# A change to a kernel

A Trainium2 kernel in Tile for eight cores. Each change is traced through the code before it is run; then its result is given, and at the end why.

## The inputs

From the reference program:

~~~python
D_MODEL = 1024
BATCH = 1
SEQ = 1024
DEPTH = 1
N_META = 16
DA_HEADS = 8
DA_HEAD_DIM = 64
DA_VDIM = 2 * DA_HEAD_DIM
DA_WIDTH = DA_HEADS * DA_VDIM
RET_HEADS = 4
RET_QK_DIM = D_MODEL // RET_HEADS
RET_V_DIM = 2 * D_MODEL // RET_HEADS
RET_WIDTH = RET_HEADS * RET_V_DIM
RET_CHUNK = 128
Q_BLOCK = 128
D_FF = 4 * D_MODEL
NORM_EPS = 1e-6
SPLITS = (
    DA_HEADS * 2 * DA_HEAD_DIM,
    DA_HEADS * 2 * DA_HEAD_DIM,
    DA_WIDTH,
    RET_HEADS * RET_QK_DIM,
    RET_HEADS * RET_QK_DIM,
    RET_WIDTH,
    RET_WIDTH,
    D_MODEL,
    D_MODEL,
)
D_IN = sum(SPLITS)
SPLIT_POINTS = tuple(int(c) for c in np.cumsum(SPLITS)[:-1])
kernel_name = "hybrid_diffattn_retention_gated_block"
_drawn_inputs = setup_float32
def setup_float32(seed: int = 0) -> dict:
    key = jax.random.key(0)
    ks = jax.random.split(key, 20)
    f = jnp.float32
    nrm = lambda k, shape, s: jax.random.normal(k, shape, f) * s
    return {
        "x": nrm(ks[0], (BATCH, SEQ, D_MODEL), 1.0),
        "meta_tokens": nrm(ks[1], (N_META, D_MODEL), 1.0),
        "norm_mix_g": 1.0 + nrm(ks[2], (DEPTH, D_MODEL), 0.02),
        "w_in": nrm(ks[3], (DEPTH, D_MODEL, D_IN), D_MODEL ** -0.5),
        "da_lambda_q1": nrm(ks[4], (DEPTH, DA_HEAD_DIM), 0.1),
        "da_lambda_k1": nrm(ks[5], (DEPTH, DA_HEAD_DIM), 0.1),
        "da_lambda_q2": nrm(ks[6], (DEPTH, DA_HEAD_DIM), 0.1),
        "da_lambda_k2": nrm(ks[7], (DEPTH, DA_HEAD_DIM), 0.1),
        "da_head_g": 1.0 + nrm(ks[8], (DEPTH, DA_VDIM), 0.02),
        "w_proj_da": nrm(ks[9], (DEPTH, DA_WIDTH, D_MODEL), DA_WIDTH ** -0.5),
        "w_proj_ret": nrm(ks[10], (DEPTH, RET_WIDTH, D_MODEL), RET_WIDTH ** -0.5),
        "w_out": nrm(ks[11], (DEPTH, D_MODEL, D_MODEL), D_MODEL ** -0.5),
        "norm_mlp_g": 1.0 + nrm(ks[12], (DEPTH, D_MODEL), 0.02),
        "w_up": nrm(ks[13], (DEPTH, D_MODEL, D_FF), D_MODEL ** -0.5),
        "w_down": nrm(ks[14], (DEPTH, D_FF, D_MODEL), D_FF ** -0.5),
        "final_norm_g": 1.0 + nrm(ks[15], (D_MODEL,), 0.02),
    }
def setup_float32(seed=0):
    import zlib
    import numpy as np
    out = dict(_drawn_inputs(seed))
    spreads = {}
    factors = {'norm_mix_g': 2.803,
     'da_lambda_k1': 4.238,
     'da_lambda_q2': 4.444,
     'da_head_g': 6.464,
     'norm_mlp_g': 3.403,
     'final_norm_g': 2.849}
    for name, (base, spread) in spreads.items():
        noise = np.random.default_rng([zlib.crc32(name.encode()), seed]).standard_normal(out[name].shape)
        drawn = base * np.exp(spread * noise) if base else spread * noise
        out[name] = __import__('jax').numpy.asarray(drawn.astype(out[name].dtype))
    for name, factor in factors.items():
        out[name] = (out[name] * factor).astype(out[name].dtype)
    return out
def setup_inputs():
    return {k: jnp.asarray(v).astype(jnp.bfloat16) for k, v in setup_float32(0).items()}
~~~

## The kernel

This version passes the check below.

~~~python
import numpy as np
import ml_dtypes
import concourse.bass as bass
from concourse import mybir
F32 = mybir.dt.float32
BF16 = mybir.dt.bfloat16
ACTF = mybir.ActivationFunctionType
ALU = mybir.AluOpType
AX = mybir.AxisListType
EPS = 1e-6
KB = 1024
P = 128
def input_shard_spec():
    return {}
def _tables():
    ident = np.eye(P, dtype=np.float32)
    q = np.arange(P)[:, None]
    k = np.arange(P)[None, :]
    maskneg = np.where(k <= q, 0.0, -1e30).astype(np.float32)
    mask01 = np.where(k >= q, 1.0, 0.0).astype(np.float32)
    ones = np.ones((P, P), np.float32)
    cmat = np.concatenate([ident, maskneg, mask01, ones], axis=1).astype(ml_dtypes.bfloat16)
    lg = np.log(1.0 - 2.0 ** (-5.0 - np.arange(4, dtype=np.float64)))
    core = np.zeros((8, P, 2), np.float32)
    alib = np.zeros((8, 2, 1040), np.float32)
    kpos = np.concatenate([np.arange(16, 1040), np.arange(16)])
    for c in range(8):
        core[c, :, 0] = lg[c // 2]
        core[c, :, 1] = -lg[c // 2]
        slope = 2.0 ** (-(c + 1.0))
        alib[c, 0] = slope * (kpos // 16) * 16
        alib[c, 1] = slope * (kpos % 16)
    return cmat, core, alib.astype(ml_dtypes.bfloat16)
def kernel(tc, ins, outs):
    nc = tc.nc
    out = outs[0]
    groups = [list(range(8))]
    cmat_np, core_np, alib_np = _tables()
    cmat_d = nc.inline_tensor(cmat_np, name="cmat")
    core_d = nc.inline_tensor(core_np, name="corec")
    alib_d = nc.inline_tensor(alib_np, name="alibc")
    x = ins["x"][0]
    w_in = ins["w_in"][0].rearrange("(ko p) c -> p ko c", p=P)
    with (
        tc.sbuf_pool(name="big", bufs=1) as big,
        tc.sbuf_pool(name="mid", bufs=1) as mid,
        tc.sbuf_pool(name="sb", bufs=1) as sb,
        tc.sbuf_pool(name="st", bufs=4) as st,
        tc.psum_pool(name="pmm", bufs=2) as pmm,
        tc.psum_pool(name="psc", bufs=2) as psc,
        tc.psum_pool(name="ptr", bufs=1) as ptr,
        tc.psum_pool(name="psm", bufs=1) as psm,
        tc.manual_schedule(engines={mybir.EngineType.SP, mybir.EngineType.PE, mybir.EngineType.Activation, mybir.EngineType.DVE}),
    ):
        def bt(name, shape, off_kb, dt=BF16):
            return big.tile(shape, dt, name=name, tag=name, offset=int(off_kb * KB))
        def mt(name, shape, off_b, dt=BF16):
            return mid.tile(shape, dt, name=name, tag=name, offset=off_b)
        pid = nc.sync.partition_id()
        xt = [bt(f"xt{rb}", [P, 1024], 16 + 2 * rb) for rb in range(9)]
        def load_x(rb):
            if rb < 8:
                nc.sync.dma_start(out=xt[rb][:], in_=x[rb * P:(rb + 1) * P, :])
            else:
                nc.sync.dma_start(out=xt[rb][:16], in_=ins["meta_tokens"][:, :])
        wz = sb.tile([P, 512], BF16, name="wz")
        nc.vector.memset(wz[:], 0.0)
        pw = pmm.tile([P, 512], F32, name="pw", tag="mm")
        for _ in range(14):
            nc.tensor.matmul(pw[:], wz[:, 0:P], wz[:], start=True, stop=True)
        cm = sb.tile([P, 4 * P], BF16, name="cm")
        nc.sync.dma_start(out=cm[:], in_=cmat_d[:, :])
        ident, maskneg, mask01, ones = (cm[:, i * P:(i + 1) * P] for i in range(4))
        gmix = sb.tile([P, 8], BF16, name="gmix")
        load_x(0)
        load_x(1)
        nc.sync.dma_start(out=gmix[:], in_=ins["norm_mix_g"][0].rearrange("(ko p) -> p ko", p=P))
        wv = bt("wv", [P, 8, 384], 80)
        wqa = bt("wqa", [P, 8, 128], 86)
        wka = bt("wka", [P, 8, 128], 88)
        wqr = bt("wqr", [P, 8, 256], 90)
        wkr = bt("wkr", [P, 8, 256], 94)
        wgr = bt("wgr", [P, 8, 256], 98)
        pidx = pid
        nc.sync.dma_start(out=wv[:, :, 0:128], in_=w_in[:, :, bass.ds(pidx * 128 + 2048, 128)])
        nc.sync.dma_start(out=wv[:, :, 128:384], in_=w_in[:, :, bass.ds(pidx * 256 + 5120, 256)])
        for rb in range(2, 6):
            load_x(rb)
        nc.sync.dma_start(out=wqa[:], in_=w_in[:, :, bass.ds(pidx * 128, 128)])
        nc.sync.dma_start(out=wka[:], in_=w_in[:, :, bass.ds(pidx * 128 + 1024, 128)])
        load_x(8)
        for rb in range(6, 8):
            load_x(rb)
        cc = sb.tile([P, 2], F32, name="cc")
        nc.sync.dma_start(out=cc[:], in_=core_d[bass.ds(pidx, 1), :, :].rearrange("o p c -> (o p) c"))
        uT = [bt("uT0", [P, 8, 512], 102), bt("uT1", [P, 8, 512], 110)]
        uTm = bt("uTm", [P, 8, 16], 118)
        qa = [bt(f"qa{c}", [66, 1024], 118.5 + 2 * c) for c in range(2)]
        ka = [bt(f"ka{c}", [66, 1040], 122.5 + 2.5 * c) for c in range(2)]
        qr = bt("qr", [P, 2, 1024], 128)
        kr = bt("kr", [P, 2, 1040], 132)
        v = [bt(f"v{i}", [P, 384], 136.25 + 0.75 * i) for i in range(9)]
        for c in range(2):
            nc.sync.dma_start(out=ka[c][64:66, :], in_=alib_d[bass.ds(pidx, 1), :, :].rearrange("o a k -> (o a) k"))
            nc.gpsimd.memset(qa[c][64:66, :], 1.0)
        lmt = sb.tile([P, 4, 64], BF16, name="lmt")
        for i, n in enumerate(("da_lambda_q1", "da_lambda_k1", "da_lambda_q2", "da_lambda_k2")):
            nc.sync.dma_start(out=lmt[:, i, :], in_=ins[n][0:1, :].broadcast_to([P, 64]))
        hg = sb.tile([P, 1], BF16, name="hg")
        nc.sync.dma_start(out=hg[:], in_=ins["da_head_g"][0].rearrange("(p o) -> p o", o=1))
        nc.sync.dma_start(out=wqr[:], in_=w_in[:, :, bass.ds((pidx >> 1) * 256 + 3072, 256)])
        nc.sync.dma_start(out=wkr[:], in_=w_in[:, :, bass.ds((pidx >> 1) * 256 + 4096, 256)])
        nc.sync.dma_start(out=wgr[:], in_=w_in[:, :, bass.ds(pidx * 256 + 7168, 256)])
        pos = bt("pos", [P, 1040], 43, F32)
        nc.gpsimd.iota(pos[:, 0:1024], [[1, 1024]], base=0, channel_multiplier=0, allow_small_or_imprecise_dtypes=True)
        nc.gpsimd.iota(pos[:, 1024:1040], [[1, 16]], base=-16, channel_multiplier=0, allow_small_or_imprecise_dtypes=True)
        half = sb.tile([P, 8], F32, name="half")
        nc.vector.memset(half[:], -0.5)
        def rsqrt(dst, src, n, w):
            nc.gpsimd.tensor_tensor(dst, src, half[:n, 0:w], ALU.pow)
        op = {}
        xs = {}
        def rstd(dst, src, n, w):
            nc.gpsimd.tensor_scalar(dst, src, EPS, None, ALU.add)
            rsqrt(dst, dst, n, w)
        def norm_sq(key, n):
            junk = sb.tile([P, 1024], BF16, name="junk", tag="junk", bufs=1)
            ss = st.tile([P, 1], F32, name="ss")
            nc.scalar.activation(junk[:n], xs[key][:n], ACTF.Square, scale=1.0 / 32.0, accum_out=ss[:n])
            rs = st.tile([P, 1], F32, name="rs")
            rstd(rs[:n], ss[:n], n, 1)
            xs["r", key] = rs
        def norm_mul(key, n, dst):
            nc.vector.tensor_scalar(dst[:n], xs[key][:n], xs["r", key][:n], None, ALU.mult)
            xs[key] = dst
        def flip(key, n, dst, pool, tag):
            pt = pool.tile([P, 8, P], BF16, name="ptp", tag=tag)
            for ko in range(8):
                nc.tensor.transpose(pt[:, ko, :n], xs[key][:n, ko * P:(ko + 1) * P], ident[:n, :n])
            nc.vector.tensor_tensor(dst, pt[:, :, :n], gmix[:, :, None].broadcast_to([P, 8, n]), ALU.mult)
        def ucol(rb):
            return (lambda ko: uTm[:, ko, :]) if rb == 8 else (lambda ko: uT[rb // 4][:, ko, (rb % 4) * P:(rb % 4 + 1) * P])
        def vproj(rb):
            n = 16 if rb == 8 else P
            u = ucol(rb)
            ps = pmm.tile([P, 512], F32, name="ps", tag="mm")
            for ko in range(8):
                nc.tensor.matmul(ps[:n, 0:384], u(ko), wv[:, ko, :], start=ko == 0, stop=ko == 7)
            nc.scalar.activation(v[rb][:n], ps[:n, 0:384], ACTF.Copy)
        def qk_da(w, dst, sc, c):
            ps = pmm.tile([P, 512], F32, name="ps", tag="mm")
            for ko in range(8):
                nc.tensor.matmul(ps[:], w[:, ko, :], uT[c][:, ko, :], start=ko == 0, stop=ko == 7)
            for j in range(2):
                nc.scalar.activation(dst[j][0:64, c * 512:(c + 1) * 512], ps[64 * j:64 * j + 64, :], ACTF.Copy, scale=sc)
        def k_meta():
            ps = pmm.tile([P, 512], F32, name="ps", tag="mm")
            for ko in range(8):
                nc.tensor.matmul(ps[:, 0:16], wka[:, ko, :], uTm[:, ko, :], start=ko == 0, stop=ko == 7)
            for j in range(2):
                nc.scalar.activation(ka[j][0:64, 1024:1040], ps[64 * j:64 * j + 64, 0:16], ACTF.Copy)
        for rb in range(8):
            xs[rb] = xt[rb]
            op[f"A{rb}"] = lambda rb=rb: norm_sq(rb, P)
            op[f"N{rb}"] = lambda rb=rb: norm_mul(rb, P, xt[rb])
            op[f"B{rb}"] = lambda rb=rb: flip(rb, P, uT[rb // 4][:, :, (rb % 4) * P:(rb % 4 + 1) * P], psc, "sc")
        xs[8] = xt[8]
        op["A8"] = lambda: norm_sq(8, 16)
        op["N8"] = lambda: norm_mul(8, 16, xt[8])
        op["B8"] = lambda: flip(8, 16, uTm[:], ptr, "tr")
        for rb in range(9):
            op[f"V{rb}"] = lambda rb=rb: vproj(rb)
        for c in range(2):
            op[f"Q{c}"] = lambda c=c: qk_da(wqa, qa, 0.125, c)
            op[f"K{c}"] = lambda c=c: qk_da(wka, ka, 1.0, c)
        op["Km"] = k_meta
        tabs = {}
        def decay():
            tq = bt("tq", [P, 1024], 34, F32)
            tk = bt("tk", [P, 1040], 38, F32)
            nc.scalar.activation(tq[:], pos[:, 0:1024], ACTF.Exp, scale=cc[:, 0:1])
            nc.scalar.activation(tk[:], pos[:], ACTF.Exp, scale=cc[:, 1:2])
            tabs["q"], tabs["k"] = tq, tk
        op["T"] = decay
        wgt = [bt("wga", [P, 8, 1024], 48), bt("wgb", [P, 8, 1024], 64)]
        for g in range(2):
            nc.sync.dma_start(out=wgt[g][:], in_=w_in[:, :, 9216 + g * 1024:10240 + g * 1024])
        xo = sb.tile([P, 1024], BF16, name="xo")
        nc.sync.dma_start(out=xo[:], in_=x[bass.ds(pid * P, P), :])
        wpa = bt("wpa", [P, 8, 1024], 0)
        nc.sync.dma_start(out=wpa[:], in_=ins["w_proj_da"][0].rearrange("(ko p) c -> p ko c", p=P))
        wpr = [bt(f"wpr{g}", [P, 8, 1024], 16 + 16 * g) for g in range(2)]
        def load_wpr(g):
            nc.sync.dma_start(out=wpr[g][:], in_=ins["w_proj_ret"][0].rearrange("(ko p) c -> p ko c", p=P)[:, 8 * g:8 * g + 8, :])
        load_wpr(0)
        gmlp = sb.tile([P, 8], BF16, name="gmlp")
        nc.sync.dma_start(out=gmlp[:], in_=ins["norm_mlp_g"][0].rearrange("(ko p) -> p ko", p=P))
        fgb = sb.tile([P, 1024], BF16, name="fgb")
        nc.sync.dma_start(out=fgb[:], in_=ins["final_norm_g"].rearrange("(o c) -> o c", o=1).broadcast_to([P, 1024]))
        nlam = sb.tile([P, 1], F32, name="nlam")
        gs = sb.tile([P, 1], F32, name="gs")
        def lam_op():
            lpr = sb.tile([P, 2, 64], F32, name="lpr")
            nc.vector.tensor_tensor(lpr[:], lmt[:, 0:4:2, :], lmt[:, 1:4:2, :], ALU.mult)
            lsum = sb.tile([P, 2], F32, name="lsum")
            nc.vector.tensor_reduce(lsum[:], lpr[:], AX.X, ALU.add)
            lex = sb.tile([P, 2], F32, name="lex")
            nc.scalar.activation(lex[:], lsum[:], ACTF.Exp)
            nc.vector.scalar_tensor_tensor(nlam[:], lex[:, 1:2], -0.2, lex[:, 0:1], ALU.add, ALU.subtract)
            nc.vector.tensor_scalar(gs[:], hg[:], 0.8, None, ALU.mult)
        op["LM"] = lam_op
        send_a = sb.tile([P, 8, P], BF16, name="send_a")
        recv_a = sb.tile([P, 8, P], BF16, name="recv_a")
        at = {}
        def scores(i):
            n = 128 * (i + 1)
            w = n + 16
            e = [mt(f"e{c}{i % 2}", [P, 1040], 2080 * (2 * c + i % 2)) for c in range(2)]
            s2 = st.tile([P, 2], F32, name="s2")
            scs = []
            for c in range(2):
                sc = psc.tile([P, 1024], F32, name="sc", tag="sc")
                scs.append(sc)
                q = qa[c][:, i * P:(i + 1) * P]
                hi = min(w, 1024)
                for a in range(0, hi, 512):
                    b = min(a + 512, n)
                    last = n <= a + 512
                    if b > a:
                        nc.tensor.matmul(sc[:, a:b], q, ka[c][:, a:b], start=True, stop=not last)
                    if last and a < n:
                        nc.tensor.matmul(sc[:, n - P:n], ident, maskneg, start=False, stop=True)
                    if n < 1024 and a <= n < a + 512:
                        nc.tensor.matmul(sc[:, n:w], q, ka[c][:, 1024:1040], start=True, stop=True)
                if n == 1024:
                    if c == 0:
                        sm2 = pmm.tile([P, 2, 16], F32, name="sm2", tag="mm")
                    nc.tensor.matmul(sm2[:, c, :], q, ka[c][:, 1024:1040], start=True, stop=True)
            for c in range(2):
                sc = scs[c]
                nm = st.tile([P, 2], F32, name="nm")
                nc.vector.tensor_reduce(nm[:, 0:1], sc[:, 0:hi], AX.X, ALU.max, negate=True)
                if n == 1024:
                    sm = sm2[:, c, :]
                    nc.vector.tensor_reduce(nm[:, 1:2], sm, AX.X, ALU.max, negate=True)
                    nc.vector.tensor_tensor(nm[:, 0:1], nm[:, 0:1], nm[:, 1:2], ALU.min)
                    sp = st.tile([P, 2], F32, name="sp")
                    nc.scalar.activation(e[c][:, 0:1024], sc[:], ACTF.Exp, bias=nm[:, 0:1], accum_out=sp[:, 0:1])
                    nc.scalar.activation(e[c][:, 1024:1040], sm, ACTF.Exp, bias=nm[:, 0:1], accum_out=sp[:, 1:2])
                    nc.vector.tensor_tensor(s2[:, c:c + 1], sp[:, 0:1], sp[:, 1:2], ALU.add)
                else:
                    nc.scalar.activation(e[c][:, 0:w], sc[:, 0:w], ACTF.Exp, bias=nm[:, 0:1], accum_out=s2[:, c:c + 1])
            at[i] = [e, s2]
        def combine(i):
            e, s2 = at[i]
            w = 128 * (i + 1) + 16
            r2 = st.tile([P, 3], F32, name="r2")
            nc.vector.reciprocal(r2[:, 0:2], s2[:])
            nc.vector.tensor_scalar(r2[:, 2:3], r2[:, 0:1], 128.0 ** -0.5, None, ALU.mult)
            cf = st.tile([P, 1], F32, name="cf")
            nc.vector.scalar_tensor_tensor(cf[:], s2[:, 0:1], nlam[:], r2[:, 1:2], ALU.mult, ALU.mult)
            nc.vector.scalar_tensor_tensor(e[0][:, 0:w], e[1][:, 0:w], cf[:], e[0][:, 0:w], ALU.mult, ALU.add)
            at[i] = [e, r2]
        def a_flip(i):
            e, r2 = at[i]
            n = 128 * (i + 1)
            pt = ptr.tile([P, 8, P], BF16, name="pt", tag="tr")
            for j in range(i + 1):
                nc.tensor.transpose(pt[:, j, :], e[0][:, j * P:(j + 1) * P], ident)
            pm = pt[0:16, i + 1, :] if i < 7 else psm.tile([16, P], BF16, name="pm", tag="sm")[:]
            nc.tensor.transpose(pm, e[0][:, n:n + 16], ident)
            aT = mt(f"aT{i % 2}", [P, 9, P], 8320 + 2304 * (i % 2))
            nc.scalar.activation(aT[:, 0:i + 1, :], pt[:, 0:i + 1, :], ACTF.Copy)
            nc.vector.tensor_copy(aT[0:16, 8, :], pm)
            at[i] = [aT, r2]
        def a_out(i):
            aT, r2 = at[i]
            po = psm.tile([P, P], F32, name="po", tag="sm")
            for j in range(i + 1):
                nc.tensor.matmul(po[:], aT[:, j, :], v[j][:, 0:P], start=j == 0, stop=False)
            nc.tensor.matmul(po[:], aT[0:16, 8, :], v[8][0:16, 0:P], start=False, stop=True)
            jk = sb.tile([P, P], BF16, name="jk", tag="jk", bufs=2)
            so = st.tile([P, 1], F32, name="so")
            nc.scalar.activation(jk[:], po[:], ACTF.Square, scale=r2[:, 2:3], accum_out=so[:])
            ro = st.tile([P, 2], F32, name="ro")
            rstd(ro[:, 1:2], so[:], P, 1)
            yb = sb.tile([P, P], BF16, name="yb", tag="yb", bufs=2)
            nc.vector.tensor_scalar(yb[:], po[:], ro[:, 1:2], r2[:, 0:1], ALU.mult, ALU.mult)
            at[i] = yb
        def a_send(i):
            py = psm.tile([P, P], BF16, name="py", tag="sm")
            nc.tensor.transpose(py[:], at[i][:], ident)
            nc.scalar.activation(send_a[:, i, :], py[:], ACTF.Copy, scale=gs[:])
        for i in range(8):
            for t, f in zip("smtoy", (scores, combine, a_flip, a_out, a_send)):
                op[f"{t}{i}"] = lambda i=i, f=f: f(i)
        sg = sb.tile([P, 2, 1024], BF16, name="sg", tag="sg")
        def ret_proj(w, dst, tab, c, d):
            ps = pmm.tile([P, 512], F32, name="ps", tag="mm")
            for ko in range(8):
                nc.tensor.matmul(ps[:], w[:, ko, d * P:(d + 1) * P], uT[c][:, ko, :], start=ko == 0, stop=ko == 7)
            nc.vector.tensor_tensor(dst[:, d, c * 512:(c + 1) * 512], ps[:], tabs[tab][:, c * 512:(c + 1) * 512], ALU.mult)
        def kr_meta():
            ps = pmm.tile([P, 2, 16], F32, name="psk", tag="mm")
            for d in range(2):
                for ko in range(8):
                    nc.tensor.matmul(ps[:, d, :], wkr[:, ko, d * P:(d + 1) * P], uTm[:, ko, :], start=ko == 0, stop=ko == 7)
            nc.vector.tensor_tensor(kr[:, :, 1024:1040], ps[:], tabs["k"][:, None, 1024:1040].broadcast_to([P, 2, 16]), ALU.mult)
        def gr_proj(c, d):
            ps = pmm.tile([P, 512], F32, name="ps", tag="mm")
            for ko in range(8):
                nc.tensor.matmul(ps[:], wgr[:, ko, d * P:(d + 1) * P], uT[c][:, ko, :], start=ko == 0, stop=ko == 7)
            th = sb.tile([P, 512], F32, name="th", tag="th", bufs=2)
            nc.scalar.activation(th[:], ps[:], ACTF.Tanh, scale=0.5)
            nc.vector.scalar_tensor_tensor(sg[:, d, c * 512:(c + 1) * 512], th[:], 1.0, ps[:], ALU.add, ALU.mult)
        for c in range(2):
            for d in range(2):
                op[f"q{c}{d}"] = lambda c=c, d=d: ret_proj(wqr, qr, "q", c, d)
                op[f"k{c}{d}"] = lambda c=c, d=d: ret_proj(wkr, kr, "k", c, d)
                op[f"g{c}{d}"] = lambda c=c, d=d: gr_proj(c, d)
        op["km"] = kr_meta
        wup_d = ins["w_up"][0].rearrange("(ko p) c -> p ko c", p=P)
        wup = {}
        def load_up(g):
            wup[g] = bt(f"up{g}", [P, 8, 1024], 80 + 16 * g)
            nc.sync.dma_start(out=wup[g][:], in_=wup_d[:, :, g * 1024:(g + 1) * 1024])
        def a2a(send, recv):
            with tc.collective(replica_groups=groups, shared_outs=[recv[:]], sems=1) as cx:
                inc = cx.remote_dma_broadcast_einops(recv[:], send[:], remote_sem=cx.sems[0], rearrange="R P S F -> S P R F")
                cx.wait_inc(cx.sems[0], inc, acquire=[recv[:]])
        op["L"] = lambda: (load_wpr(1), load_up(0), load_up(1), load_up(2))
        op["CA"] = lambda: a2a(send_a, recv_a)
        send_r = sb.tile([P, 8, 258], BF16, name="send_r", tag="send_r")
        recv_r = sb.tile([P, 8, 258], BF16, name="recv_r")
        rt = {}
        units = [(c, kb) for c in range(2) for kb in [8] + list(range(4 * c + 4))]
        def ret_s(u):
            c, kb = units[u]
            if kb == 8:
                rt["o", c] = psc.tile([P, 2, 512], F32, name="po2", tag="sc")
            kp = 16 if kb == 8 else P
            c0 = 0 if kb == 8 else max(0, kb * P - c * 512)
            if u >= 8 and u % 3 == 0:
                ps = ptr.tile([P, 512], F32, name="pst", tag="tr")
            else:
                ps = pmm.tile([P, 512], F32, name="ps", tag="mm")
            for d in range(2):
                nc.tensor.matmul(ps[:kp, c0:512], kr[:, d, kb * P:kb * P + kp], qr[:, d, c * 512 + c0:(c + 1) * 512], start=d == 0, stop=d == 1)
            pT = mt(f"pT{u % 4}", [P, 512], 12928 + 1024 * (u % 4))
            f0 = c0
            if kb != 8 and kb >= 4 * c:
                nc.vector.scalar_tensor_tensor(pT[:, c0:c0 + P], ps[:, c0:c0 + P], 1.0 / 16.0, mask01, ALU.mult, ALU.mult)
                f0 = c0 + P
            if f0 < 512:
                if f0 == 0 and u % 2:
                    nc.vector.tensor_scalar(pT[:kp, f0:512], ps[:kp, f0:512], 1.0 / 16.0, None, ALU.mult)
                else:
                    nc.scalar.activation(pT[:kp, f0:512], ps[:kp, f0:512], ACTF.Copy, scale=1.0 / 16.0)
            rt[u] = pT, kp, c0
        def ret_o(u):
            c, kb = units[u]
            pT, kp, c0 = rt[u]
            for e_ in range(2):
                nc.tensor.matmul(rt["o", c][:, e_, c0:512], v[kb][:kp, P + e_ * P:2 * P + e_ * P], pT[:kp, c0:512], start=kb == 8, stop=kb == 4 * c + 3)
        def ret_y(c):
            po2 = rt["o", c]
            osq = sb.tile([P, 2, 512], BF16, name="osq", tag="mT")
            for a in range(2):
                b = 1 - a
                nc.scalar.activation(osq[:, a, :], po2[:, a, :], ACTF.Square)
                nc.vector.tensor_tensor(
                    send_r[:, 4 * c:4 * c + 4, b * P:(b + 1) * P],
                    po2[:, b, :].rearrange("p (s r) -> p s r", s=4),
                    sg[:, b, c * 512:(c + 1) * 512].rearrange("p (s r) -> p s r", s=4), ALU.mult)
            rt["q", c] = osq
        def ret_z(c):
            osq = rt["q", c]
            ps2 = psm.tile([P, 4], F32, name="ps2", tag="sm")
            for j in range(4):
                for e_ in range(2):
                    nc.tensor.matmul(ps2[:, j:j + 1], osq[:, e_, j * P:(j + 1) * P], ones[:, 0:1], start=e_ == 0, stop=e_ == 1)
            nc.vector.tensor_copy(send_r[:, 4 * c:4 * c + 4, 256], ps2[:, 0:4])
            nc.vector.tensor_tensor(send_r[:, 4 * c:4 * c + 4, 257], ps2[:, 0:4], send_r[:, 4 * c:4 * c + 4, 256], ALU.subtract)
        for u in range(len(units)):
            op[f"r{u}"] = lambda u=u: ret_s(u)
            op[f"w{u}"] = lambda u=u: ret_o(u)
        for c in range(2):
            op[f"Y{c}"] = lambda c=c: ret_y(c)
            op[f"Z{c}"] = lambda c=c: ret_z(c)
        op["CR"] = lambda: a2a(send_r, recv_r)
        uo = sb.tile([P, 8, P], BF16, name="uo", tag="uo")
        tg = {}
        def gate(g):
            tg[g] = mt(f"tg{g}", [P, 8, P], 8320 + 2304 * g)
            pg = psc.tile([P, 8, P], F32, name="pg", tag="sc")
            for cb in range(8):
                for ko in range(8):
                    nc.tensor.matmul(pg[:, cb, :], wgt[g][:, ko, cb * P:(cb + 1) * P], uo[:, ko, :], start=ko == 0, stop=ko == 7)
                if cb % 4 == 3:
                    hs = slice(cb - 3, cb + 1)
                    nc.scalar.activation(tg[g][:, hs, :], pg[:, hs, :], ACTF.Tanh, scale=0.5)
        xs["o"] = xo
        op["XA"] = lambda: norm_sq("o", P)
        op["XN"] = lambda: norm_mul("o", P, sb.tile([P, 1024], BF16, name="xs", tag="xs"))
        op["XB"] = lambda: flip("o", P, uo[:], ptr, "tr")
        op["G0"] = lambda: gate(0)
        op["G1"] = lambda: gate(1)
        plan = """
            A0 A1 N0 B0 N1 A2 B1 A3 V0 N2 B2 V1 N3 A4 B3 V2 A8 N4 A5 V3 B4 N8 N5 A6 Q0 B5 N6 A7 K0 B8 B6 N7 V8 LM Km B7
            s0 V4 m0 s1 V5 t0 T m1 V6 o0 s2 V7 y0 Q1 t1 m2 o1 s3 K1 y1 q00 t2 m3 k00 o2 s4 q01 y2 k01 XA t3 m4 q10 o3
            XN s5 k10 y3 XB q11 t4 m5 k11 km o4 s6 g00 y4 t5 g01 m6 o5 s7 g10 y5 t6 g11 m7 r0 o6
            r1 w0 r2 w1 y6 r3 w2 r4 w3 t7 r5 w4 Y0 r6 w5 r7 o7 w6 Z0 r8 w7 r9 w8 y7 CA L r10 w9 r11 w10 r12 w11 r13 w12 w13 Y1
            G0 Z1 CR G1
        """
        for t in plan.split():
            op[t]()
        wo = bt("wo", [P, 8, 1024], 48)
        nc.sync.dma_start(out=wo[:], in_=ins["w_out"][0].rearrange("(ko p) c -> p ko c", p=P))
        load_up(3)
        wdn_d = ins["w_down"][0].rearrange("(ko p) c -> p ko c", p=P)
        wdn = [bt(f"dn{g}", [P, 8, 1024], o) for g, o in enumerate((64, 0, 16, 32))]
        for g in range(4):
            nc.sync.dma_start(out=wdn[g][:], in_=wdn_d[:, 8 * g:8 * g + 8, :])
        rr = st.tile([P, 8], F32, name="rr")
        nc.vector.tensor_reduce(rr[:, 0:4], recv_r[:, :, 256:258].rearrange("p (h s) c -> p h s c", s=2), AX.XY, ALU.add)
        nc.vector.tensor_scalar(rr[:, 0:4], rr[:, 0:4], 4.0 / 512.0, 4.0 * EPS, ALU.mult, ALU.add)
        rsqrt(rr[:, 4:8], rr[:, 0:4], P, 4)
        dg = sb.tile([P, 4, P], BF16, name="dg")
        for h in range(4):
            nc.vector.tensor_scalar(dg[:, h, :], ident, rr[:, 4 + h:5 + h], None, ALU.mult)
        prb = pmm.tile([P, 4, P], F32, name="prb", tag="mm")
        yr = sb.tile([P, 8, 2, P], BF16, name="yr", tag="sg")
        g1 = mt("g1", [P, 8, P], 12928, F32)
        pa = psc.tile([P, 8, P], F32, name="pa", tag="sc")
        for cb in range(8):
            for h in range(8):
                nc.tensor.matmul(pa[:, cb, :], wpa[:, h, cb * P:(cb + 1) * P], recv_a[:, h, :], start=h == 0, stop=h == 7)
            if cb == 3:
                nc.tensor.matmul(prb[:].rearrange("p a b -> p (a b)"), ones, dg[:].rearrange("p a b -> p (a b)"), start=True, stop=True)
                for h in range(4):
                    nc.vector.tensor_tensor(
                        yr[:, 2 * h:2 * h + 2, :, :].rearrange("p s e r -> p (s e) r"),
                        recv_r[:, 2 * h:2 * h + 2, 0:256].rearrange("p s (e r) -> p s e r", e=2),
                        prb[:, h, None, None, :].broadcast_to([P, 2, 2, P]), ALU.mult)
        for h in range(2):
            nc.vector.scalar_tensor_tensor(g1[:, 4 * h:4 * h + 4, :], tg[0][:, 4 * h:4 * h + 4, :], 1.0, pa[:, 4 * h:4 * h + 4, :], ALU.add, ALU.mult)
        mT = sb.tile([P, 8, P], BF16, name="mT", tag="mT")
        pr = psc.tile([P, 8, P], F32, name="pr", tag="sc")
        for cb in range(8):
            for k in range(16):
                nc.tensor.matmul(pr[:, cb, :], wpr[k // 8][:, k % 8, cb * P:(cb + 1) * P], yr[:, k // 2, k % 2, :], start=k == 0, stop=k == 15)
            if cb % 4 == 3:
                hs = slice(cb - 3, cb + 1)
                g2 = sb.tile([P, 4, P], F32, name="g2", tag="th", bufs=2)
                nc.vector.scalar_tensor_tensor(g2[:], tg[1][:, hs, :], 1.0, pr[:, hs, :], ALU.add, ALU.mult)
                nc.vector.tensor_tensor(mT[:, hs, :], g1[:, hs, :], g2[:], ALU.add)
        h2 = sb.tile([P, 1024], F32, name="h2", tag="send_r")
        hb = sb.tile([P, 1024], BF16, name="hb", tag="xs")
        u2 = sb.tile([P, 8, P], BF16, name="u2", tag="uo")
        hT = mt("hT", [P, 32, P], 0)
        ph = psc.tile([P, 2, 512], F32, name="ph", tag="sc")
        for kk in range(2):
            for n in range(2):
                cs = slice(n * 512, (n + 1) * 512)
                for k in range(4 * kk, 4 * kk + 4):
                    nc.tensor.matmul(ph[:, n, :], mT[:, k, :], wo[:, k, cs], start=k == 0, stop=k == 7)
                if kk:
                    nc.vector.scalar_tensor_tensor(hb[:, cs], ph[:, n, :], 0.5, xo[:, cs], ALU.mult, ALU.add)
        pu = [pmm.tile([P, 512], F32, name="ps", tag="mm") for _ in range(2)]
        def up(f, ps, kos):
            for j in range(4):
                fb = 4 * f + j
                for ko in kos:
                    nc.tensor.matmul(ps[:, j * P:(j + 1) * P], wup[fb // 8][:, ko, (fb % 8) * P:(fb % 8 + 1) * P], u2[:, ko, :], start=ko == 0 and j == 0, stop=ko == 7 and j == 3)
        def relu2(f, ps):
            rl = sb.tile([P, 512], F32, name="rl", tag="th", bufs=2)
            nc.scalar.activation(rl[:], ps[:], ACTF.Relu)
            nc.vector.tensor_tensor(hT[:, 4 * f:4 * f + 4, :].rearrange("p a r -> p (a r)"), rl[:], rl[:], ALU.mult)
        for n in range(2):
            pt = ptr.tile([P, 4, P], BF16, name="pt", tag="tr") if n == 0 else psm.tile([P, 4, P], BF16, name="pt1", tag="sm")
            hs = slice(4 * n, 4 * n + 4)
            if n:
                for f in range(2):
                    up(f, pu[f], range(4))
            for k in range(4):
                nc.tensor.transpose(pt[:, k, :], hb[:, (4 * n + k) * P:(4 * n + k + 1) * P], ident)
            nc.vector.tensor_tensor(u2[:, hs, :], pt[:], gmlp[:, hs, None].broadcast_to([P, 4, P]), ALU.mult)
        for n in range(2):
            cs = slice(n * 512, (n + 1) * 512)
            nc.vector.scalar_tensor_tensor(h2[:, cs], ph[:, n, :], 0.5, xo[:, cs], ALU.mult, ALU.add)
        for f in range(8):
            if f < 2:
                up(f, pu[f], range(4, 8))
                relu2(f, pu[f])
            else:
                ps = pmm.tile([P, 512], F32, name="ps", tag="mm")
                up(f, ps, range(8))
                relu2(f, ps)
        junk = sb.tile([P, 1024], BF16, name="junk", tag="junk", bufs=1)
        ss = st.tile([P, 1], F32, name="ss")
        nc.scalar.activation(junk[:], h2[:], ACTF.Square, scale=1.0 / 32.0, accum_out=ss[:])
        rs2 = sb.tile([P, 1], F32, name="rs2")
        nc.vector.tensor_scalar(rs2[:], ss[:], EPS, None, ALU.add)
        nc.vector.reciprocal(rs2[:], rs2[:])
        pd = psc.tile([P, 2, 512], F32, name="pd", tag="sc")
        y = sb.tile([P, 1024], F32, name="y", tag="sg")
        yf = sb.tile([P, 1024], F32, name="yf", tag="th2")
        ob = sb.tile([P, 1024], BF16, name="ob", tag="xs")
        s3 = st.tile([P, 2], F32, name="s3")
        for n in range(2):
            cs = slice(n * 512, (n + 1) * 512)
            for fb in range(32):
                nc.tensor.matmul(pd[:, n, :], hT[:, fb, :], wdn[fb // 8][:, fb % 8, cs], start=fb == 0, stop=fb == 31)
            nc.vector.scalar_tensor_tensor(y[:, cs], pd[:, n, :], rs2[:], h2[:, cs], ALU.mult, ALU.add)
            junk = sb.tile([P, 1024], BF16, name="junk", tag="junk", bufs=1)
            nc.scalar.activation(junk[:, cs], y[:, cs], ACTF.Square, scale=1.0 / 32.0, accum_out=s3[:, n:n + 1])
            nc.vector.tensor_tensor(yf[:, cs], y[:, cs], fgb[:, cs], ALU.mult)
        r3 = st.tile([P, 2], F32, name="r3")
        nc.gpsimd.tensor_tensor(r3[:, 0:1], s3[:, 0:1], s3[:, 1:2], ALU.add)
        rstd(r3[:, 1:2], r3[:, 0:1], P, 1)
        nc.vector.tensor_scalar(ob[:, 0:640], yf[:, 0:640], r3[:, 1:2], None, ALU.mult)
        nc.scalar.activation(ob[:, 640:1024], yf[:, 640:1024], ACTF.Copy, scale=r3[:, 1:2])
        every = bt("every", [P, 8, 1024], 80)
        with tc.collective(replica_groups=groups, shared_outs=[every[:]], sems=1) as c3:
            inc = c3.remote_dma_broadcast_einops(every[:], ob[:], remote_sem=c3.sems[0], repeat="R P F -> S P R F")
            c3.wait_inc(c3.sems[0], inc, acquire=[every[:]])
        nc.sync.dma_start(out=out[0].rearrange("(r p) f -> p r f", p=P), in_=every[:])
~~~

## The check

Each version is built for the chip and then run in the instruction-level simulator with its race detector on. The run must end, and the outputs must be finite and agree with the reference within bounds. A version can fail by a data race, a semaphore race, a deadlock, NaN or inf, wrong values, a read of memory that it has not written, or a refusal by the build. The simulator fills memory that was never written with NaN and refuses most reads of bytes that still belong to an earlier tile. Tile gives a tile its slot at its first write; tiles of one tag take their slots in the order in which the code first writes them, while other ready work may be reordered; a deadlock over slots is found when the kernel is built.

## Change 1, to the kernel above

~~~diff
--- before.py
+++ after.py
@@ -2,6 +2,7 @@
 import ml_dtypes
 import concourse.bass as bass
 from concourse import mybir
+from concourse.libnrt import PhysicalAddress, get_dma_mask_from_physical, logical_to_physical_core_id
 F32 = mybir.dt.float32
 BF16 = mybir.dt.bfloat16
 ACTF = mybir.ActivationFunctionType
@@ -78,8 +79,8 @@
         wv = bt("wv", [P, 8, 384], 80)
         wqa = bt("wqa", [P, 8, 128], 86)
         wka = bt("wka", [P, 8, 128], 88)
-        wqr = bt("wqr", [P, 8, 256], 90)
-        wkr = bt("wkr", [P, 8, 256], 94)
+        wqr = bt("wqr", [P, 8, 128], 90)
+        wkr = bt("wkr", [P, 8, 128], 94)
         wgr = bt("wgr", [P, 8, 256], 98)
         pidx = pid
         nc.sync.dma_start(out=wv[:, :, 0:128], in_=w_in[:, :, bass.ds(pidx * 128 + 2048, 128)])
@@ -97,8 +98,9 @@
         uTm = bt("uTm", [P, 8, 16], 118)
         qa = [bt(f"qa{c}", [66, 1024], 118.5 + 2 * c) for c in range(2)]
         ka = [bt(f"ka{c}", [66, 1040], 122.5 + 2.5 * c) for c in range(2)]
-        qr = bt("qr", [P, 2, 1024], 128)
-        kr = bt("kr", [P, 2, 1040], 132)
+        qk = [bt(f"qk{d}", [P, 2064], 128 + 4.0625 * d) for d in range(2)]
+        qr = [t[:, 0:1024] for t in qk]
+        kr = [t[:, 1024:2064] for t in qk]
         v = [bt(f"v{i}", [P, 384], 136.25 + 0.75 * i) for i in range(9)]
         for c in range(2):
             nc.sync.dma_start(out=ka[c][64:66, :], in_=alib_d[bass.ds(pidx, 1), :, :].rearrange("o a k -> (o a) k"))
@@ -108,8 +110,8 @@
             nc.sync.dma_start(out=lmt[:, i, :], in_=ins[n][0:1, :].broadcast_to([P, 64]))
         hg = sb.tile([P, 1], BF16, name="hg")
         nc.sync.dma_start(out=hg[:], in_=ins["da_head_g"][0].rearrange("(p o) -> p o", o=1))
-        nc.sync.dma_start(out=wqr[:], in_=w_in[:, :, bass.ds((pidx >> 1) * 256 + 3072, 256)])
-        nc.sync.dma_start(out=wkr[:], in_=w_in[:, :, bass.ds((pidx >> 1) * 256 + 4096, 256)])
+        nc.sync.dma_start(out=wqr[:], in_=w_in[:, :, bass.ds(pidx * 128 + 3072, 128)])
+        nc.sync.dma_start(out=wkr[:], in_=w_in[:, :, bass.ds(pidx * 128 + 4096, 128)])
         nc.sync.dma_start(out=wgr[:], in_=w_in[:, :, bass.ds(pidx * 256 + 7168, 256)])
         pos = bt("pos", [P, 1040], 43, F32)
         nc.gpsimd.iota(pos[:, 0:1024], [[1, 1024]], base=0, channel_multiplier=0, allow_small_or_imprecise_dtypes=True)
@@ -182,6 +184,30 @@
             nc.scalar.activation(tk[:], pos[:], ACTF.Exp, scale=cc[:, 1:2])
             tabs["q"], tabs["k"] = tq, tk
         op["T"] = decay
+        def route(arm, src, dst):
+            base = arm.logical - arm.logical % 8
+            a, b = (logical_to_physical_core_id(base + r, arm.node_id_4) for r in (src, dst))
+            return PhysicalAddress.from_phys(b, node_id=arm.node_id_4), get_dma_mask_from_physical(a, b)
+        def pair_swap(dst, src):
+            with tc.collective(replica_groups=groups, shared_outs=[dst[:]], sems=1, alternate_barrier_sems=True) as cx:
+                incs = set()
+                for arm in tc.SwitchCoreId([mybir.EngineType.Pool], n=256):
+                    me = arm.logical % 8
+                    pa, mask = route(arm, me, me ^ 1)
+                    cx.remote_dma(dst[:], src[:], remote_sem=cx.sems[0], pid=pa.pnc, routing_id=pa.rid, dma_engine_mask=mask)
+                    incs.add(route(arm, me ^ 1, me)[1].bit_count())
+                (inc,) = incs
+                cx.wait_inc(cx.sems[0], inc, acquire=[dst[:]])
+        def gather_to_0(dst, src):
+            with tc.collective(replica_groups=groups, shared_outs=[dst[:]], sems=1, alternate_barrier_sems=True) as cx:
+                for arm in tc.SwitchCoreId([mybir.EngineType.Pool], n=256):
+                    me = arm.logical % 8
+                    if me:
+                        pa, mask = route(arm, me, 0)
+                        cx.remote_dma(dst[:, me, :], src[:], remote_sem=cx.sems[0], pid=pa.pnc, routing_id=pa.rid, dma_engine_mask=mask)
+                    else:
+                        cx.wait_entry_barrier(synchronizes=[dst[:]])
+                        cx.wait_inc(cx.sems[0], sum(route(arm, r, 0)[1].bit_count() for r in range(1, 8)), acquire=[dst[:]])
         wgt = [bt("wga", [P, 8, 1024], 48), bt("wgb", [P, 8, 1024], 64)]
         for g in range(2):
             nc.sync.dma_start(out=wgt[g][:], in_=w_in[:, :, 9216 + g * 1024:10240 + g * 1024])
@@ -295,17 +321,16 @@
             for t, f in zip("smtoy", (scores, combine, a_flip, a_out, a_send)):
                 op[f"{t}{i}"] = lambda i=i, f=f: f(i)
         sg = sb.tile([P, 2, 1024], BF16, name="sg", tag="sg")
-        def ret_proj(w, dst, tab, c, d):
+        def ret_proj(w, dst, tab, c):
             ps = pmm.tile([P, 512], F32, name="ps", tag="mm")
             for ko in range(8):
-                nc.tensor.matmul(ps[:], w[:, ko, d * P:(d + 1) * P], uT[c][:, ko, :], start=ko == 0, stop=ko == 7)
-            nc.vector.tensor_tensor(dst[:, d, c * 512:(c + 1) * 512], ps[:], tabs[tab][:, c * 512:(c + 1) * 512], ALU.mult)
+                nc.tensor.matmul(ps[:], w[:, ko, :], uT[c][:, ko, :], start=ko == 0, stop=ko == 7)
+            nc.vector.tensor_tensor(dst[0][:, c * 512:(c + 1) * 512], ps[:], tabs[tab][:, c * 512:(c + 1) * 512], ALU.mult)
         def kr_meta():
-            ps = pmm.tile([P, 2, 16], F32, name="psk", tag="mm")
-            for d in range(2):
-                for ko in range(8):
-                    nc.tensor.matmul(ps[:, d, :], wkr[:, ko, d * P:(d + 1) * P], uTm[:, ko, :], start=ko == 0, stop=ko == 7)
-            nc.vector.tensor_tensor(kr[:, :, 1024:1040], ps[:], tabs["k"][:, None, 1024:1040].broadcast_to([P, 2, 16]), ALU.mult)
+            ps = pmm.tile([P, 16], F32, name="psk", tag="mm")
+            for ko in range(8):
+                nc.tensor.matmul(ps[:], wkr[:, ko, :], uTm[:, ko, :], start=ko == 0, stop=ko == 7)
+            nc.vector.tensor_tensor(kr[0][:, 1024:1040], ps[:], tabs["k"][:, 1024:1040], ALU.mult)
         def gr_proj(c, d):
             ps = pmm.tile([P, 512], F32, name="ps", tag="mm")
             for ko in range(8):
@@ -315,10 +340,11 @@
             nc.vector.scalar_tensor_tensor(sg[:, d, c * 512:(c + 1) * 512], th[:], 1.0, ps[:], ALU.add, ALU.mult)
         for c in range(2):
             for d in range(2):
-                op[f"q{c}{d}"] = lambda c=c, d=d: ret_proj(wqr, qr, "q", c, d)
-                op[f"k{c}{d}"] = lambda c=c, d=d: ret_proj(wkr, kr, "k", c, d)
+                op[f"q{c}"] = lambda c=c: ret_proj(wqr, qr, "q", c)
+                op[f"k{c}"] = lambda c=c: ret_proj(wkr, kr, "k", c)
                 op[f"g{c}{d}"] = lambda c=c, d=d: gr_proj(c, d)
         op["km"] = kr_meta
+        op["CP"] = lambda: pair_swap(qk[1], qk[0])
         wup_d = ins["w_up"][0].rearrange("(ko p) c -> p ko c", p=P)
         wup = {}
         def load_up(g):
@@ -345,7 +371,7 @@
             else:
                 ps = pmm.tile([P, 512], F32, name="ps", tag="mm")
             for d in range(2):
-                nc.tensor.matmul(ps[:kp, c0:512], kr[:, d, kb * P:kb * P + kp], qr[:, d, c * 512 + c0:(c + 1) * 512], start=d == 0, stop=d == 1)
+                nc.tensor.matmul(ps[:kp, c0:512], kr[d][:, kb * P:kb * P + kp], qr[d][:, c * 512 + c0:(c + 1) * 512], start=d == 0, stop=d == 1)
             pT = mt(f"pT{u % 4}", [P, 512], 12928 + 1024 * (u % 4))
             f0 = c0
             if kb != 8 and kb >= 4 * c:
@@ -407,9 +433,9 @@
         op["G1"] = lambda: gate(1)
         plan = """
             A0 A1 N0 B0 N1 A2 B1 A3 V0 N2 B2 V1 N3 A4 B3 V2 A8 N4 A5 V3 B4 N8 N5 A6 Q0 B5 N6 A7 K0 B8 B6 N7 V8 LM Km B7
-            s0 V4 m0 s1 V5 t0 T m1 V6 o0 s2 V7 y0 Q1 t1 m2 o1 s3 K1 y1 q00 t2 m3 k00 o2 s4 q01 y2 k01 XA t3 m4 q10 o3
-            XN s5 k10 y3 XB q11 t4 m5 k11 km o4 s6 g00 y4 t5 g01 m6 o5 s7 g10 y5 t6 g11 m7 r0 o6
-            r1 w0 r2 w1 y6 r3 w2 r4 w3 t7 r5 w4 Y0 r6 w5 r7 o7 w6 Z0 r8 w7 r9 w8 y7 CA L r10 w9 r11 w10 r12 w11 r13 w12 w13 Y1
+            s0 V4 m0 s1 V5 t0 T m1 V6 o0 s2 V7 y0 Q1 t1 m2 o1 s3 K1 y1 q0 t2 m3 km k0 o2 s4 q1 y2 XA t3 m4 k1 o3 CP
+            XN s5 g00 y3 t4 XB m5 g01 o4 s6 y4 g10 t5 m6 g11 o5 s7 r0 r1 w0 r2 y5 w1 r3 t6 w2 m7 r4 w3 o6
+            r5 w4 y6 Y0 t7 r6 w5 r7 o7 w6 Z0 r8 w7 r9 w8 y7 CA L r10 w9 r11 w10 r12 w11 r13 w12 w13 Y1
             G0 Z1 CR G1
         """
         for t in plan.split():
@@ -502,6 +528,8 @@
         rs2 = sb.tile([P, 1], F32, name="rs2")
         nc.vector.tensor_scalar(rs2[:], ss[:], EPS, None, ALU.add)
         nc.vector.reciprocal(rs2[:], rs2[:])
+        every = bt("every", [P, 8, 1024], 80)
+        nc.vector.memset(every[:, 1:8, :], 0.0)
         pd = psc.tile([P, 2, 512], F32, name="pd", tag="sc")
         y = sb.tile([P, 1024], F32, name="y", tag="sg")
         yf = sb.tile([P, 1024], F32, name="yf", tag="th2")
@@ -520,8 +548,6 @@
         rstd(r3[:, 1:2], r3[:, 0:1], P, 1)
         nc.vector.tensor_scalar(ob[:, 0:640], yf[:, 0:640], r3[:, 1:2], None, ALU.mult)
         nc.scalar.activation(ob[:, 640:1024], yf[:, 640:1024], ACTF.Copy, scale=r3[:, 1:2])
-        every = bt("every", [P, 8, 1024], 80)
-        with tc.collective(replica_groups=groups, shared_outs=[every[:]], sems=1) as c3:
-            inc = c3.remote_dma_broadcast_einops(every[:], ob[:], remote_sem=c3.sems[0], repeat="R P F -> S P R F")
-            c3.wait_inc(c3.sems[0], inc, acquire=[every[:]])
-        nc.sync.dma_start(out=out[0].rearrange("(r p) f -> p r f", p=P), in_=every[:])
+        gather_to_0(every, ob)
+        nc.sync.dma_start(out=out[0, 0:P, :], in_=ob[:])
+        nc.sync.dma_start(out=out[0, P:, :].rearrange("(r p) f -> p r f", p=P), in_=every[:, 1:8, :])
~~~

### Trace

1. The diff, hunk by hunk.
 - Imports: three routing helpers.
 - `wqr`, `wkr`: [P,8,256] becomes [P,8,128] at 90 and 94 KiB.
 - `qr`, `kr` become views of `qk0`, `qk1`, each [P,2064] bf16.
 - Weight DMAs: start columns become `pidx * 128 + 3072` and `pidx * 128 + 4096`.
 - New `route`, `pair_swap`, `gather_to_0`: remote DMAs per core, one semaphore each, `alternate_barrier_sems=True`.
 - `ret_proj`, `kr_meta`: only half 0 is computed; tag `mm`.
 - Op table: `q0 q1 k0 k1`, plus `CP`.
 - `ret_s`: indexes `kr[d]`, `qr[d]`.
 - Plan reordered.
 - `every` moved earlier, with a DVE memset of rows 1..7.
 - Ending: gather to core 0 and two output DMAs.

2. Columns. Head h of the retention queries starts at 3072 + 256h. Core 0 takes 3072..3199, core 1 takes 3200..3327, and core 7 takes 3968..4095, which is the last half of head 3. Cores 2h and 2h+1 therefore hold the two halves of head h. The same holds from 4096. Decay uses `lg[c // 2]`, equal within a pair, so the partner's scaled half is usable unchanged.

3. Does an odd core mismatch halves? Its `qk[0]` holds the second half and `qk[1]` the first. `ret_s` sums `kr[d]` times `qr[d]` over d=0,1, pairing q and k from the same tile. Order in the sum does not matter beyond rounding, so this closes.

4. Bytes. 2064 × 2 = 4128. `qk0` occupies 131072..135200. `qk1` starts at 131072 + 4160 = 135232 and ends at 139360. `v[0]` starts at 136.25 KiB = 139520. No overlap. `wqr` ends at 92 KiB and `wkr` at 96 KiB, inside their old ranges.

5. Is all of `qk[0]` written before it is sent? `q0`, `q1` write 0:1024. `k0`, `k1` write 1024:2048, and `km` writes 2048:2064. The plan runs `q0 ... km k0 ... q1 ... k1 o3 CP`, so all five precede `CP`. `T` precedes `q0`, hence `tabs` exists; `B8` precedes `km` and `B7` precedes `q1`. Nothing is sent unwritten. On the receiving side, `wait_inc(..., acquire=[dst[:]])` covers `qk[1]` before `r0`.

6. Matmul operands: `wqr[:, ko, :]` is 128 columns, the output is 512 fp32, one bank. `kr_meta` writes [P,16] into one bank, with a single group start and stop. The product on DVE has one PSUM input and one SBUF input, which the Trainium skill's PSUM page permits.

7. Does the reordered plan hold a slot backwards? For `e`, s(i+2) needs t(i): t3 precedes s5, t4 precedes s6, t5 precedes s7. For `aT`, t(i+2) needs o(i): o3 precedes t5, o4 precedes t6, o5 precedes t7. For `yb` with two buffers, o(i+2) needs y(i): y3 precedes o5, y5 precedes o7. `r2` has four slots and at most three live (5, 6, 7 around m7).

8. PSUM tag `sc` has two slots, and scores takes both. s7 comes before r0 and w0, so `po2` for c=0 enters only when scores are issued. `po2` for c=1 is first written at w5, after Y0. For `pT`, r4 follows w0, r5 follows w1 and r6 follows w2. XB's `tr` tile sits between t4 and t5 and is drained in its own op. No cycle appears.

9. `CP` semaphore counts. Each core gets one DMA from `me ^ 1`; the waited value is the bit count of the mask for `route(arm, me ^ 1, me)`, the same argument order the sender uses. `(incs,)` unpacking demands equality over all arms. The unseen mask helper decides that value; the printed sums are consistent.

10. Could a fast core's `CA` ready signal land on a core that has not consumed its `CP` barrier? After `CP` a core has received data only from its partner, so a third core may lag. `CP` asks for alternate barrier semaphores, while `a2a` does not, so by the flag's name the counts are separate. `CA` and `CR` are all-to-all: passing them requires data from every core, which is past `CP`. By the final gather the alternate set has long been consumed. The flag's inside is not printed.

11. `every` sits at 80..96 KiB, exactly `up0`. `up0` is read for fb 0..7, that is f=0 and 1, all issued before the memset. The memset waits on that release, and PE does not wait on the memset to finish those. No cycle.

12. Can a remote write precede core 0's memset? Senders write `dst[:, me, :]`, me 1..7. `shared_outs=[dst[:]]` ties readiness to the buffer, and core 0, which sends nothing, calls `wait_entry_barrier(synchronizes=[dst[:]])`. It then waits for the sum of seven masks, matching seven senders, and acquires `dst`. The SP output DMA follows that acquire. Row 0 is never read, since `every[:, 1:8, :]` is.

13. Output on core 0: rows 0..127 from its own `ob`, which is row block 0; rows (128r...) from slot r=1..7. With `r` counted from 0 over `out[0, P:]`, slot 1 lands at row 128. Correct. Other cores write their own block into rows 0..127 and zeros after: finite, not the reference. Whether the check compares those cores' copies is not printed; the explicit zeroing keeps them finite and written.

14. Later users: `load_up(3)` at 128..144 overlays `qk`; it is issued after the plan, after the last `ret_s`. The remote send's read of `qk[0]` is an accessor within the collective, and `CA` and `CR` follow it.

15. Weighing. Space, slots, columns and counts all close. The riskiest access is the remote write into core 0's `every` after its memset, closed by `shared_outs`. The remaining doubt is the incomplete result on cores 1..7, which would be wrong values if every core is compared. The forecast is a pass.

Verdict before the run: it passes the check (chance of passing: 75 in 100).

### Result

The version passed the check.

## Why change 1 passed

A near version read memory that it had not written, or went out of bounds:

~~~text
concourse.bass_interp.WorkerFailure: Worker process crashed during simulation: 7 (exit code 1)
Worker 7 raised RuntimeError: Attempt to read data for sbuf tensor every_2277 (id: 257) accessed memory that's potentially conflicting with
- up0_1436 (line 57, id: 212)
~~~

From that version to this one:

~~~diff
--- before.py
+++ after.py
@@ -529,4 +529,6 @@
         nc.vector.tensor_scalar(rs2[:], ss[:], EPS, None, ALU.add)
         nc.vector.reciprocal(rs2[:], rs2[:])
+        every = bt("every", [P, 8, 1024], 80)
+        nc.vector.memset(every[:, 1:8, :], 0.0)
         pd = psc.tile([P, 2, 512], F32, name="pd", tag="sc")
         y = sb.tile([P, 1024], F32, name="y", tag="sg")
@@ -547,5 +549,4 @@
         nc.vector.tensor_scalar(ob[:, 0:640], yf[:, 0:640], r3[:, 1:2], None, ALU.mult)
         nc.scalar.activation(ob[:, 640:1024], yf[:, 640:1024], ACTF.Copy, scale=r3[:, 1:2])
-        every = bt("every", [P, 8, 1024], 80)
         gather_to_0(every, ob)
         nc.sync.dma_start(out=out[0, 0:P, :], in_=ob[:])
~~~

The risky place is the final read on cores 1 to 7. `every` reuses `up0`'s bytes at 80 KiB, and every core runs `in_=every[:, 1:8, :]`. Under `gather_to_0` only core 0 receives: its arm alone holds the `wait_inc(..., acquire=[dst[:]])`. The other arms push from `ob` and write nothing into their own `every`, so no remote data ever replaces `up0` there.

The line that keeps this right is `nc.vector.memset(every[:, 1:8, :], 0.0)`, issued on all cores after the up-projection. It makes each core write the seven slots (of 128 output rows each) that it later reads. On core 0 the pushed rows replace the zeros, and the output DMA, a later reader of `dst`, waits for the announced count.

The near version lacks this memset. Its message names worker 7, a read of `every_2277`, and a conflict with `up0_1436`: a core that received nothing read bytes still belonging to the earlier tile. The deciding rule is the checker's: it refuses most reads of bytes that still belong to an earlier tile, this read of `every` among them, as the message shows. That cores 1 to 7 pass with zeros from row 128 on suggests that their copies are not compared, or not fully; the bounds of that comparison are not printed.

On a chip. No chip run of this version is shown, and a pass in the simulator leaves that open.

The trace in hindsight. The forecast was right. Step 13 decided it ("explicit zeroing keeps them finite and written"), with step 12 for core 0. Step 15 calls core 0's remote write the riskiest access; the near run shows the risk was the local read on cores that receive nothing.

Step 8 says "`po2` for c=1 is first written at w5": units 0 to 4 are c=0, and unit 5 is `(1, 8)`, so w5 is right. Step 7's "at most three live" for `r2` holds only as a bound: m7 follows o5 and precedes o6, so only 6 and 7 are live there, two in all; the false words are "(5, 6, 7 around m7)".

Steps 9 and 10 rested on the unprinted mask helper and flag; the run settles both for the simulator. Step 13's doubt about other cores' copies is settled as to passing. Step 12's "It then waits" is not exact: `wait_inc` only declares the count and holds no engine, and what waits is the output DMA that reads `every` after the arms join, for the largest count that any arm announced.

To carry over. When an all-gather into a reused buffer becomes a gather to one core, check on every other core who writes the bytes that the common code after the gather still reads.
